# A change to a kernel

A Trainium2 kernel in raw Bass. Each change is traced through the code before it is run; then its result is given, and at the end why.

## The inputs

From the reference program:

~~~python
D_MODEL = 4096
BATCH = 1
SEQ = 256
DEPTH = 1
D_MIX = D_MODEL
W_CONV = D_MIX // 2
CONV_GROUPS = 16
CONV_K = 3
N_HEADS = 16
HEAD_DIM = (D_MIX - W_CONV) // N_HEADS
N_KV = 4
GQA = N_HEADS // N_KV
W_ATT = N_HEADS * HEAD_DIM
W_KV = N_KV * HEAD_DIM
L_CMP = 32
D_CMP = 16
L_SLC = 64
N_SEL = 16
N_LOCAL = 2
WIN = 512
Q_BLOCK = 128
SEL_Q_CHUNK = 32
N_BRANCH = 3
DEEPNORM_ALPHA = (2 * DEPTH) ** 0.25
DEEPNORM_BETA = (8 * DEPTH) ** -0.25
LN_EPS = 1e-5
NEG = -1e30
BIG = 1e9
SPLIT_SIZES = (W_CONV, W_CONV, W_CONV, W_CONV,
               W_ATT,
               W_KV, W_KV, W_KV, W_KV, W_KV, W_KV,
               W_ATT,
               N_HEADS * N_BRANCH)
N_IN = sum(SPLIT_SIZES)
kernel_name = "hymba_conv_nsa_deepnorm"
_drawn_inputs = setup_inputs
def setup_inputs(seed: int = 0) -> dict:
    key = jax.random.key(seed)
    ks = jax.random.split(key, 12)
    f32 = jnp.float32
    def nrm(k, shape, s):
        return jax.random.normal(k, shape, f32) * s
    return {
        "x": nrm(ks[0], (BATCH, SEQ, D_MODEL), 1.0),
        "w_in": nrm(ks[1], (DEPTH, D_MODEL, N_IN), D_MODEL ** -0.5),
        "conv_w": nrm(ks[2], (DEPTH, CONV_K, W_CONV), CONV_K ** -0.5),
        "cmp_pos_k": nrm(ks[3], (DEPTH, L_CMP, HEAD_DIM), 0.2),
        "cmp_w1_k": nrm(ks[4], (DEPTH, L_CMP * HEAD_DIM, HEAD_DIM), (L_CMP * HEAD_DIM) ** -0.5),
        "cmp_w2_k": nrm(ks[5], (DEPTH, HEAD_DIM, HEAD_DIM), HEAD_DIM ** -0.5),
        "cmp_pos_v": nrm(ks[6], (DEPTH, L_CMP, HEAD_DIM), 0.2),
        "cmp_w1_v": nrm(ks[7], (DEPTH, L_CMP * HEAD_DIM, HEAD_DIM), (L_CMP * HEAD_DIM) ** -0.5),
        "cmp_w2_v": nrm(ks[8], (DEPTH, HEAD_DIM, HEAD_DIM), HEAD_DIM ** -0.5),
        "w_out": nrm(ks[9], (DEPTH, D_MIX, D_MODEL), D_MIX ** -0.5 * DEEPNORM_BETA),
        "ln_g": 1.0 + nrm(ks[10], (DEPTH, D_MODEL), 0.02),
        "ln_b": nrm(ks[11], (DEPTH, D_MODEL), 0.02),
    }
def setup_inputs(seed=0):
    import zlib
    import numpy as np
    out = dict(_drawn_inputs(seed))
    spreads = {}
    factors = {'cmp_pos_k': 8.0,
     'cmp_w1_k': 5.151,
     'cmp_w2_k': 5.103,
     'cmp_pos_v': 5.001,
     'ln_g': 2.853,
     'ln_b': 2.87}
    for name, (base, spread) in spreads.items():
        noise = np.random.default_rng([zlib.crc32(name.encode()), seed]).standard_normal(out[name].shape)
        drawn = base * np.exp(spread * noise) if base else spread * noise
        out[name] = __import__('jax').numpy.asarray(drawn.astype(out[name].dtype))
    for name, factor in factors.items():
        out[name] = (out[name] * factor).astype(out[name].dtype)
    return out
~~~

## The kernel

This version passes the check below. Parts that the changes do not touch are left out, as marked.

~~~python
from contextlib import ExitStack
import numpy as np
import concourse.bass as bass
from concourse import mybir
F32 = mybir.dt.float32
F32R = mybir.dt.float32r
BF16 = mybir.dt.bfloat16
ALU = mybir.AluOpType
ACT = mybir.ActivationFunctionType
AX = mybir.AxisListType
P = 128
D = 4096
T = 256
TT = T // P
KT = D // P
W = 512
WC = 2048
HD = 128
NKV = 4
GQA = 4
WKV = NKV * HD
LC, DC = 32, 16
NC = T // DC - LC // DC + 1
SCALE = float(HD) ** -0.5
ALPHA = 2.0 ** 0.25
EPS = 1e-5
NEG = -1e30
C_H, C_BG, C_CG, C_ZC, C_Q = (WC * i for i in range(5))
C_KCMP = 5 * WC
C_VCMP = C_KCMP + WKV
C_KV = C_VCMP + WKV
C_ZA = C_KV + 4 * WKV
C_GATE = C_ZA + WC
NG = 48
GK = 2
GC = KT // GK
RING = 4
AHEAD = RING - 1
MLP_K = GC + 10
GATE0 = 2 * GC + 4
MLP_V = GATE0 + 3
PRO = GATE0 + 8
XP = GC
XA = 2
XS = 8
CH = 7
TURN = CH * GC
OUT0 = PRO + NKV * TURN
NOUT = D // W
LAST = OUT0 + NOUT * GC
assert TURN % RING == 0 and GC % RING == 0
ZA, KV, Q, H, CG, ZC, BG = range(CH)
PAIR = (1, 0, 1, 0, 1, 0, 2)
I_S, I_T, I_V, PERIOD = 57, 60, 65, 10
I_U = CH * GC - 15
TQ = 32
NQ = P // TQ
CP = 16
COLS = {ZA: C_ZA, Q: C_Q, H: C_H, CG: C_CG, ZC: C_ZC, BG: C_BG}
FIN = TT * NOUT
FIN_P = (1, 4, 6)
NP, NV = len(FIN_P), NOUT - len(FIN_P)
FB = 6
STORES = ((0, 2, 1, 3, 4, 5, 6, 7), (0, 2, 3, 1, 5, 4, 7, 6))
LOW = 32
RA = LOW + 2
def by_pool(i):
    return i % NOUT in FIN_P
def finished(i):
    return sum(1 for k in range(i + 1) if by_pool(k) == by_pool(i))
class Signal:
    def __init__(self, sem, per=0, before=0):
        self.sem, self.per, self.before = sem, per, before
    def at(self, g, k):
        return g * self.per + (self.before + k)
def chunk_done(g, c):
    return g * TURN + (PRO + GC * (c + 1))
def landed_at(n, g=0, per=TURN):
    first, twice = PRO + KV * GC, GC // RING
    if n >= OUT0:
        extra, again = NKV * twice, 0
    else:
        extra, again = min(max((n - first) // RING + 1, 0), twice), twice
    return g * (16 * (per // RING + again)) + 16 * (n // RING + 1 + extra)
def build(nc, x, w_in, conv_w, pos_k, w1_k, w2_k, pos_v, w1_v, w2_v, w_out, ln_g, ln_b, out):
# ... lines 86 to 88 left out
    with ExitStack() as ctx:
        top = [(nc.sbuf_base + 31) // 32 * 32]
        def region(kib):
            at = top[0]
            top[0] += int(kib * 1024)
            return at
        def place(name, shape, dt, at):
            return nc.alloc_sbuf_tensor_at(name, shape, dt, offset=at)
        def own(name, shape, dt):
            size = int(np.prod(shape[1:])) * (2 if dt == BF16 else 4)
            return place(name, shape, dt, region((size + 31) // 32 * 32 / 1024))
        r_x = region(64)
        xt_hi = place("xt_hi", [P, KT, T], F32R, r_x)
        xt_lo = place("xt_lo", [P, KT, T], F32R, r_x + 32 * 1024)
# ... lines 103 to 111 left out
        raw = [own(f"raw{i}", [P, GK * W], F32) for i in range(RING)]
        parts = [own(f"parts{i}", [P, 2, GK * W], F32R) for i in range(RING)]
        w_hi, w_lo = ([w[:, i, :] for w in parts] for i in range(2))
# ... lines 115 to 123 left out
        q_lo = place("q_lo", [P, GQA, T], F32R, r_q)
        q_hi = own("q_hi", [P, GQA, T], F32R)
        z_t = own("z_t", [P, GQA, T], F32)
        r_prob = top[0]
        prob = own("prob", [P, 2, 3, P], F32)
        p_t = own("p_t", [P, 2, 3, P], F32)
        pc_t = own("pc_t", [P, T], F32)
        conv = place("conv", [P, 4, T], F32, r_prob)
        att = own("att", [P, T], F32)
        ident = own("ident", [P, P], F32)
        causal = own("causal", [P, P], F32)
        c_neg = own("c_neg", [P, TT, NC], F32)
        c_ok = own("c_ok", [P, TT, NC], F32)
        taps = own("taps", [P, 3, 16], F32)
        taps_g = own("taps_g", [P, 3, 4], F32)
        gates = own("gates", [P, TT, NG], F32)
        gates_g = own("gates_g", [P, TT, GQA * 3], F32)
        kc = own("kc", [P, NKV, DC], F32)
        vc = own("vc", [P, NKV, HD], F32)
        vc_g = own("vc_g", [P, HD], F32)
        sc = own("sc", [P, TT, NC], F32)
        ec = own("ec", [P, TT, TQ], F32)
        c_max = own("c_max", [P, TT], F32)
        s_max = own("s_max", [P, TT, 2], F32)
        s_neg = own("s_neg", [P, TT, 2], F32)
        s_sum = own("s_sum", [P, TT, 3], F32)
# ... lines 150 to 170 left out
        bank = [ctx.enter_context(nc.psum_tensor(f"bank{i}", [P, W], F32)) for i in range(8)]
        def sem(name):
            return ctx.enter_context(nc.semaphore(name))
        landed = [sem(f"landed{i}") for i in range(RING)]
        s_hi = sem("s_hi")
        s_lo = sem("s_lo")
# ... lines 177 to 184 left out
        a_ps, a_h, a_l = sem("a_ps"), sem("a_h"), sem("a_l")
        a_pad = sem("a_pad")
        ec_0 = sem("ec_0")
        hid_4_in, hid_ps, hid_in = sem("hid_4_in"), sem("hid_ps"), sem("hid_in")
        gate_t_in, gates_ps, gates_in = sem("gate_t_in"), sem("gates_ps"), sem("gates_in")
        kc_ps, kc_in, vc_ps, vc_in = sem("kc_ps"), sem("kc_in"), sem("vc_ps"), sem("vc_in")
        group_in = Signal(sem("group_in"), 5)
        g_tok = Signal(sem("g_tok"), 2)
        g_in = Signal(sem("g_in"), 1)
        y_in = Signal(sem("y_in"), 2)
        y_hi = Signal(sem("y_hi"), 2)
        y_lo = Signal(sem("y_lo"), 2)
        za_tok = Signal(sem("za_tok"), 2)
# ... lines 198 to 205 left out
        mask_v = Signal(sem("mask_v"), 5 * GQA)
        mx_v = Signal(sem("mx_v"), 4 * GQA)
        neg_v = Signal(sem("neg_v"), 2 * GQA)
        exp_in = Signal(sem("exp_in"), GQA)
        rcp_v = Signal(sem("rcp_v"), 3 * GQA)
        p_in = Signal(sem("p_in"), 2 * GQA)
        pt_in = Signal(sem("pt_in"), GQA)
        o_ps = Signal(sem("o_ps"), GQA)
        o_in = Signal(sem("o_in"), GQA)
        o_hi = Signal(sem("o_hi"), GQA)
        o_lo = Signal(sem("o_lo"), GQA)
        h_tok = Signal(sem("h_tok"), 2)
        u_tok = Signal(sem("u_tok"), 2)
# ... lines 219 to 240 left out
        def as_f32(ap):
            return ap.bitcast(F32)
        def a_block(i, part, b):
            h, g0 = b // 2, b % 2 * 2
            src = bank[4 + b][:, :].rearrange("p (g t) -> p g t", g=2)
            return a_t[:, i, h, part, g0:g0 + 2, 0:T - h * DC], src[:, :, h * DC:T]
        def scores_of(t, b):
            if t == 0:
                at = b * (CP + P) + CP
                return bank[4][:, at:at + P]
            return bank[5][:, CP:CP + T] if b == 0 else bank[7][:, 0:T]
        @block.sync
        def _(sp):
            def load(slot, src, shape):
                k, c = shape
                dst = raw[slot][:, 0:k * c].rearrange("p (k c) -> p k c", k=k)
                sp.dma_start(dst, src).then_inc(landed[slot], 16)
            def rows(w, r0, n, c0, width):
                return w[bass.ds(r0, n * P), bass.ds(c0, width)].rearrange("(k p) c -> p k c", p=P)
# ... lines 260 to 272 left out
            def x_piece(q):
                cols = slice(q * D // XP, (q + 1) * D // XP)
                sp.dma_start(x_tok[:, :, cols], x[:, cols].rearrange("(t p) c -> p t c", p=P)
                             ).then_inc(x_in[q % XS], 16)
# ... lines 277 to 316 left out
        def _(pool):
# ... lines 318 to 338 left out
            for i in range(2):
                for part in range(2):
                    pool.memset(as_f32(a_t[:, i, 1, part, :, T - DC:T]), 0.0).then_inc(a_pad, 1)
            for half in range(2):
                pool.wait_ge(s_const, 4 + half)
                pool.affine_select(out=fold[:, :], in_=fold[:, :], compare_op=ALU.not_equal, fill=1.0,
                                   base=-half * (P // 2), pattern=[[-1, P // 2]], channel_multiplier=1
                                   ).then_inc(s_const, 1)
            pool.wait_ge(kc_in, 1)
            pool.wait_ge(vc_in, 1)
            pool.wait_ge(gates_in, 1)
            pool.wait_ge(taps_in, 1)
            with pool.Fori(0, NKV) as g:
                pool.wait_ge(cv.sem, cv.at(g, 0))
                for dst, src in ((keys[:, 0, 0:CP], kc[:, bass.ds(g, 1), :]),
                                 (keys[:, 1, 0:CP], kc[:, bass.ds(g, 1), :]),
                                 (vc_g[0:NC, :], vc[0:NC, bass.ds(g, 1), :])):
                    pool.tensor_copy(dst, src.rearrange("p a n -> p (a n)")).then_inc(group_in.sem, 1)
                pool.tensor_copy(taps_g[:, :, :], taps[:, :, bass.ds(g * 4, 4)]).then_inc(group_in.sem, 1)
                pool.tensor_copy(gates_g[:, :, :], gates[:, :, bass.ds(g * (3 * GQA), 3 * GQA)]
                                 ).then_inc(group_in.sem, 1)
            pool.wait_ge(s_used, OUT0)
            pool.dma_start(gamma[:, :], ln_g.to_broadcast([P, D])).then_inc(norm_in, 16)
            def residual(c0, b):
                pool.dma_start(x_res[b][:, :, :], x[:, bass.ds(c0, W)].rearrange("(t p) c -> p t c", p=P)
                               ).then_inc(res_in[b], 16)
            def times_gamma(c0, t):
                v = y[:, t, bass.ds(c0, W)]
                pool.tensor_tensor(v, v, gamma[:, bass.ds(c0, W)], ALU.mult).then_inc(y_gamma, 1)
            def affine_rows(half):
                cols = slice(half * D // 2, (half + 1) * D // 2)
                for row, n, src in ((0, 2, ln_g), (2, 1, ln_b), (LOW, 1, ln_g), (LOW + 1, 1, ln_b)):
                    pool.dma_start(affine_raw[row:row + n, :], src[:, cols].to_broadcast([n, D // 2])
                                   ).then_inc(affine_raw_in, 16)
# ... lines 373 to 395 left out
            for t in range(TT):
                pool.wait_ge(y_stat, 2 * NOUT - 1 + t)
                times_gamma((NOUT - 1) * W, t)
                for k in range(NP):
# ... lines 400 to 402 left out
                    v = y[:, t, FIN_P[k] * W:(FIN_P[k] + 1) * W]
                    pool.tensor_tensor(v, v, offset[:, k, :], ALU.add).then_inc(n_out_p, 1)
        @block.scalar
        def _(act):
            def split(n, g=0, per=TURN):
                s = n % RING
                act.wait_ge(landed[s], landed_at(n, g, per))
                if n >= RING:
                    act.wait_ge(s_used, g * per + (n - AHEAD))
                act.activation(w_hi[s][:, :], raw[s][:, :], ACT.Copy).then_inc(s_hi, 1)
            def x_high(q):
                act.wait_ge(xt_ps, q + 1)
                act.activation(xt_hi[:, GK * q:GK * (q + 1), :], bank[4 + q % 4][:, :].rearrange(
                    "p (k t) -> p k t", k=GK), ACT.Copy).then_inc(xt_h, 1)
            def a_high(i):
                for b in range(4):
                    act.wait_ge(a_ps, 4 * i + b + 1)
                    dst, src = a_block(i, 0, b)
                    act.activation(dst, src, ACT.Copy).then_inc(a_h, 1)
            for n in range(AHEAD):
                split(n)
                if n == 0:
                    x_high(0)
            for i in range(PRO):
# ... lines 427 to 436 left out
                split(i + AHEAD)
            act.wait_ge(s_used, PRO)
            act.activation(gate_t[:, :], bank[0][:, 0:T], ACT.Copy).then_inc(gate_t_in, 1)
            act.wait_ge(hid_ps, 2)
            act.activation(hid[:, 1].rearrange("p g n -> p (g n)"), bank[3][:, 0:64],
                           ACT.Silu).then_inc(hid_in, 1)
            act.wait_ge(gates_ps, 1)
            act.activation(gates[:, :, :], bank[1][:, 0:T].rearrange("p (t c) -> p t c", t=TT)[:, :, P - NG:P],
                           ACT.Sigmoid).then_inc(gates_in, 1)
            def evacuate(dst, func, c, g, done):
                act.wait_ge(s_used, chunk_done(g, c))
                for t in range(TT):
                    act.activation(dst[:, t, :], bank[2 * PAIR[c] + t][:, :], func
                                   ).then_inc(done.sem, 1)
            with act.Fori(0, NKV) as g:
                for i in range(TURN):
                    if i == 5:
                        for b in range(2):
                            act.wait_ge(y_in.sem, y_in.at(g, b + 1))
                            act.activation(mix_hi[:, bass.ds(g * 4 + (12 + 2 * b), 2), :],
                                           conv[:, 2 * b:2 * b + 2, :], ACT.Copy).then_inc(y_hi.sem, 1)
                    if i == GC * (ZA + 1):
                        act.wait_ge(cv.sem, cv.at(g, 0))
# ... lines 460 to 465 left out
                    for first, ready, src, dst, done in ((GC * (KV + 1) + 6, k_in, keys, keys_hi, k_hi),
                                                         (GC * (Q + 1) + 6, q_in, q_t, q_hi, q_h)):
                        if i == first:
                            act.wait_ge(ready.sem, ready.at(g, 1))
                            if src is keys:
                                act.wait_ge(group_in.sem, group_in.at(g, 5))
                            act.activation(dst[:, :, :], src[:, :, :], ACT.Copy).then_inc(done.sem, 1)
                    for r in range(GQA):
                        if i == I_S + PERIOD * r:
# ... lines 475 to 477 left out
                                for b in range(2):
                                    last = act.activation(
                                        prob[:, b, t:2 * t + 1, :].rearrange("p k c -> p (k c)"),
                                        scores_of(t, b), ACT.Exp, scale=SCALE, bias=s_neg[:, t, b:b + 1],
                                        accum_out=s_sum[:, t, b + 1:b + 2])
                            last.then_inc(exp_in.sem, 1)
                        if i == I_V + PERIOD * r:
                            act.wait_ge(o_in.sem, o_in.at(g, r + 1))
                            act.activation(mix_hi[:, bass.ds(g * 4 + r, 1), :].rearrange("p a t -> p (a t)"),
                                           att[:, :], ACT.Copy).then_inc(o_hi.sem, 1)
                    if i == GC * (H + 1):
                        act.wait_ge(q_in.sem, q_in.at(g, 1))
                        evacuate(tok_a, ACT.Copy, H, g, h_tok)
# ... lines 491 to 493 left out
            for i in range(GC):
                if i == 5:
                    for b in range(2):
                        act.wait_ge(y_in.sem, y_in.at(NKV, b + 1))
                        act.activation(mix_hi[:, KT - 4 + 2 * b:KT - 2 + 2 * b, :],
                                       conv[:, 2 * b:2 * b + 2, :], ACT.Copy).then_inc(y_hi.sem, 1)
                split(OUT0 + i + AHEAD)
            def affine_high(half):
                act.wait_ge(affine_raw_in, 64 * (half + 1))
                act.activation(affine[:, half * D // 2:(half + 1) * D // 2], affine_raw[:, :], ACT.Copy
                               ).then_inc(affine_hi, 1)
# ... lines 505 to 511 left out
            def deviation(t):
                act.wait_ge(mv_in, t + 1)
                act.activation(std[:, t:t + 1], mv[:, t, 1:2], ACT.Sqrt, bias=eps[:, :]).then_inc(std_in, 1)
            for t in range(TT):
                deviation(t)
                act.wait_ge(terms_ps, t + 1)
                act.activation(terms_t[:, t, :], bank[0][0:RA, 0:P], ACT.Copy).then_inc(terms_t_in, 1)
                for k in range(NP):
                    i = t * NOUT + FIN_P[k]
                    v = y[:, t, FIN_P[k] * W:(FIN_P[k] + 1) * W]
                    if k == 0:
                        act.wait_ge(y_gamma, 2 * NOUT - 2)
                        act.wait_ge(rstd_in, t + 1)
                    act.activation(v, v, ACT.Copy, scale=rstd[:, t:t + 1]).then_inc(scaled, 1)
                    act.wait_ge(offset_ps, i + 1)
                    if t:
                        act.wait_ge(n_out_p, (t - 1) * NP + k + 1)
                    act.activation(offset[:, k, :], bank[2 + i % FB][:, :], ACT.Copy
                                   ).then_inc(offset_in, 1)
        @block.vector
        def _(dve):
            def split(n, g=0, per=TURN, width=GK * W):
                s = n % RING
                dve.wait_ge(s_hi, g * per + (n + 1))
                dve.tensor_tensor(w_lo[s][:, 0:width], raw[s][:, 0:width], as_f32(w_hi[s][:, 0:width]),
                                  ALU.subtract).then_inc(s_lo, 1)
            def low(dst, src, high, done):
                dve.tensor_tensor(dst, src, as_f32(high), ALU.subtract).then_inc(done, 1)
            def x_low(q):
                dve.wait_ge(xt_h, q + 1)
                rows = slice(GK * q, GK * (q + 1))
                low(xt_lo[:, rows, :], bank[4 + q % 4][:, :].rearrange("p (k t) -> p k t", k=GK),
                    xt_hi[:, rows, :], xt_l)
            def a_low(i):
                for b in range(4):
                    dve.wait_ge(a_h, 4 * i + b + 1)
                    dst, src = a_block(i, 1, b)
                    low(dst, src, a_block(i, 0, b)[0], a_l)
            def a_tokens(i):
                for t in range(TT):
                    dve.wait_ge(s_used, (GC, GATE0)[i])
                    for h in range(2):
                        last = dve.tensor_tensor(
                            a_tok[:, i, h, t, :].rearrange("p (g d) -> p g d", g=NKV),
                            bank[2 * i + t][:, :].rearrange("p (g d) -> p g d", g=NKV),
                            pos_sb[:, i, h:h + 1, :].to_broadcast([P, NKV, HD]), ALU.add)
                        last.then_inc(a_in, 1)
            dve.memset(conv[:, :, :], 0.0).then_inc(cv.sem, 1)
            for t in range(TT):
                dve.memset(tok_b[:, t, :], 0.0).then_inc(zc_tok.sem, 1)
            dve.memset(ec[:, :, :], 0.0).then_inc(ec_0, 1)
            for n in range(AHEAD):
                split(n)
                if n == 0:
                    x_low(0)
            for i in range(PRO):
                if i < XP - 1:
                    x_low(i + 1)
# ... lines 570 to 589 left out
                    a_low(1)
                if i == MLP_V + 4:
                    dve.wait_ge(s_used, i)
                    dve.tensor_copy(hid_4[:, 1].rearrange("p l e -> p (l e)"), bank[2][:, 0:2 * HD]
                                    ).then_inc(hid_4_in, 1)
                split(i + AHEAD)
            dve.wait_ge(vc_ps, 1)
            dve.tensor_copy(vc[0:NC, :, :], bank[7][0:NC, :].rearrange("p (g d) -> p g d", g=NKV)
                            ).then_inc(vc_in, 1)
            def gate(g):
                dve.wait_ge(s_used, chunk_done(g, -1))
                dve.wait_ge(zc_tok.sem, zc_tok.at(g, 0))
                for t in range(TT):
                    dve.tensor_tensor(tok_b[:, t, :], bank[4 + t][:, :], tok_b[:, t, :], ALU.mult
                                      ).then_inc(g_tok.sem, 1)
            def quarter(a):
                return slice(TQ * a, TQ * (a + 1))
            def features(dst, src, a):
                for c in range(NQ):
                    last = dve.transpose(
                        dst[quarter(c)].rearrange("p f (t n) -> p t f n", t=TT)[:, :, :, quarter(a)],
                        src[quarter(a)][:, :, :, quarter(c)])
                return last
            def blocks_of(tok):
                return tok[:, :, :].rearrange("p t (f c) -> p t f c", c=P)
            def conv_gate(g, a):
                if a == 0:
                    dve.wait_ge(g_tok.sem, g_tok.at(g, 2))
                last = features(q_t, blocks_of(tok_b), a)
                if a == NQ - 1:
                    last.then_inc(g_in.sem, 1)
            def conv_out(g):
                dve.wait_ge(cv.sem, cv.at(g, 0))
                dve.wait_ge(g_in.sem, g_in.at(g, 1))
                for b in range(2):
                    v = conv[:, 2 * b:2 * b + 2, :]
                    dve.tensor_tensor(v, q_t[:, 2 * b:2 * b + 2, :], v, ALU.mult).then_inc(y_in.sem, 1)
            def conv_low(g, block0):
                for b in range(2):
                    dve.wait_ge(y_hi.sem, y_hi.at(g, b + 1))
                    at = bass.ds(block0 + 2 * b, 2)
                    low(mix_lo[:, at, :], conv[:, 2 * b:2 * b + 2, :], mix_hi[:, at, :], y_lo.sem)
            with dve.Fori(0, NKV) as g:
                for i in range(TURN):
# ... lines 634 to 658 left out
                    for r in range(GQA):
# ... lines 660 to 705 left out
                                last.then_inc(p_in.sem, 1)
                        a = i - (I_T + PERIOD * r)
                        if a == 0:
                            dve.wait_ge(ec_0, 1)
                            dve.wait_ge(p_in.sem, p_in.at(g, 2 * r + 2))
                        if 0 <= a < NQ:
                            dve.transpose(pc_t[0:TQ].rearrange("p (t n) -> p t n", t=TT)[:, :, quarter(a)],
                                          ec[quarter(a)])
                            for c in range(NQ):
                                last = dve.transpose(
                                    p_t[quarter(c)].rearrange("p b k n -> p (b k) n")[:, :, quarter(a)],
                                    prob[quarter(a)].rearrange("p b k n -> p (b k) n")[:, :, quarter(c)])
                        if a == NQ - 1:
                            last.then_inc(pt_in.sem, 1)
                        if i == I_V + PERIOD * r:
                            dve.wait_ge(o_ps.sem, o_ps.at(g, r + 1))
                            dve.wait_ge(z_in.sem, z_in.at(g, 1))
                            dve.tensor_tensor(att[:, :], bank[6][:, 0:T], z_t[:, r, :], ALU.mult
                                              ).then_inc(o_in.sem, 1)
                        if i == I_V + PERIOD * r + 1:
                            dve.wait_ge(o_hi.sem, o_hi.at(g, r + 1))
# ... lines 727 to 756 left out
            def tile_sums(c, b, t):
                dve.scalar_tensor_tensor(out=y[:, t, bass.ds(c * W, W)], in0=x_res[b][:, t, :],
                                         scalar=ALPHA, in1=bank[2 * (1 - b) + t][:, :],
                                         op0=ALU.mult, op1=ALU.add).then_inc(y_sum, 1)
            def tile_stats(c, t, sums):
                dve.wait_ge(y_sum, sums)
                st = stats[:, t, bass.ds(c, 1), :].rearrange("p a s -> p (a s)")
                dve.bn_stats(st, y[:, t, bass.ds(c * W, W)]).then_inc(y_stat, 1)
            def chunk_sums(c, b, loads, done, before):
                dve.wait_ge(s_used, done)
                dve.wait_ge(res_in[b], loads)
                for t in range(TT):
                    tile_sums(c, b, t)
                for t in range(TT):
                    tile_stats(c, t, before + (t + 1))
# ... lines 772 to 783 left out
            def affine_low(half):
                v = affine[LOW:RA, half * D // 2:(half + 1) * D // 2]
                dve.wait_ge(affine_hi, half + 1)
                low(v, affine_raw[LOW:RA, :], v, affine_lo)
# ... lines 788 to 799 left out
            def mean_var(t):
                tile_sums(NOUT - 1, 1, t)
                tile_stats(NOUT - 1, t, 4 + 2 * (NOUT - 1) + t + 1)
                dve.wait_ge(y_stat, 2 * NOUT - 1 + t)
                dve.bn_aggr(mv[:, t, :], stats[:, t, :, :].rearrange("p c s -> p (c s)")
                            ).then_inc(mv_in, 1)
            def scale_shift(t):
                dve.wait_ge(std_in, t + 1)
                dve.reciprocal(rstd[:, t:t + 1], std[:, t:t + 1]).then_inc(rstd_in, 1)
                dve.wait_ge(rstd_in, t + 1)
                for dst, n in ((shift[:, t:t + 1], 1), (terms[:, t, 0:RA:LOW].bitcast(F32R), 2)):
                    dve.scalar_tensor_tensor(out=dst, in0=mv[:, t, 0:1].to_broadcast([P, n]), scalar=-1.0,
                                             in1=rstd[:, t:t + 1].to_broadcast([P, n]),
                                             op0=ALU.mult, op1=ALU.mult).then_inc(shift_in, 1)
                dve.wait_ge(shift_in, 2 * t + 2)
                dve.tensor_tensor(terms[:, t, 1:2], shift[:, t:t + 1], terms[:, t, 0:1], ALU.subtract
                                  ).then_inc(terms_in, 1)
            def finish(i):
                t, c = divmod(i, NOUT)
                v = y[:, t, c * W:(c + 1) * W]
                dve.wait_ge(y_gamma, 2 * NOUT - 2 if c < NOUT - 1 else 2 * NOUT - 1 + t)
                dve.wait_ge(offset_ps, i + 1)
                dve.scalar_tensor_tensor(out=v, in0=v, scalar=rstd[:, t:t + 1], in1=bank[2 + i % FB][:, :],
                                         op0=ALU.mult, op1=ALU.add).then_inc(n_out_v, 1)
# ... lines 824 to 837 left out
        def _(pe):
            def granule(n, hi, lo, k0, pair, first, last, rows=range(GK), tokens=range(TT)):
                s = n % RING
                for k in rows:
                    wh, wl = w_hi[s][:, k * W:(k + 1) * W], w_lo[s][:, k * W:(k + 1) * W]
                    for t in tokens:
                        xh, xl = (m[:, k0 + k, t * P:(t + 1) * P] for m in (hi, lo))
                        acc = bank[2 * pair + t][:, :]
                        pe.matmul(acc, xh, wl, start=first and k == 0, stop=False)
                        pe.matmul(acc, xh, wh, start=False, stop=False)
                        mm = pe.matmul(acc, xl, wh, start=False, stop=last and k == GK - 1)
                return mm
            def transpose(dst, src):
                rows = src.shape[0]
                return pe.transpose(dst, src, ident[0:rows, 0:rows])
            def x_transposes(q):
                pe.wait_ge(x_in[q % XS], 16 * (q // XS + 1))
                if q >= 4:
                    pe.wait_ge(xt_l, q - 3)
                for k in range(GK):
                    for t in range(TT):
                        kt = GK * q + k
                        last = transpose(bank[4 + q % 4][:, k * T + t * P:k * T + (t + 1) * P],
                                         x_tok[:, t, kt * P:(kt + 1) * P])
                last.then_inc(xt_ps, 1)
# ... lines 863 to 876 left out
            def chunk_granules(base, g, per, hi, lo, pair, steps):
                for j in range(GC):
                    steps(j)
                    n = base + j
                    if base == GC and n >= MLP_K:
                        n += 4
                    pe.wait_ge(s_lo, g * per + (n + 1))
                    granule(n, hi, lo, GK * j, pair, j == 0, j == GC - 1).then_inc(s_used, 1)
            pe.wait_ge(s_const, 1)
            x_transposes(0)
            def chunk0_steps(j):
                if j < XP - 1:
                    x_transposes(j + 1)
                pe.wait_ge(xt_l, j + 1)
            def mlp(i, j, acc):
                n = (MLP_K, MLP_V)[i] + j
                pe.wait_ge(s_lo, n + 1)
                pe.wait_ge(a_l, 4 * i + 4)
                for k in range(8):
                    h, at = divmod(8 * j + k, DC)
                    tokens = a_t[:, i, h].rearrange("p l g t -> p l (g t)")[:, :, at:NKV * T:DC]
                    mm = pe.matmul(acc.rearrange("p (l e) -> p l e", l=2), tokens,
                                   parts[n % RING][:, :, k * HD:(k + 1) * HD],
                                   start=j == 0 and k == 0, stop=j == 3 and k == 7)
                mm.then_inc(s_used, 1)
            def sum_parts(i, acc):
                pe.wait_ge(hid_4_in, i + 1)
                pe.matmul(acc, hid_4[:, i, 0, :], fold[:, :], start=True, stop=False)
                pe.matmul(acc, hid_4[:, i, 1, :], fold[:, :], start=False, stop=True).then_inc(hid_ps, 1)
            def chunk1_steps(j):
                i = GC + j + (4 if j >= MLP_K - GC else 0)
# ... lines 908 to 920 left out
                if i == MLP_K + 8:
                    pe.wait_ge(hid_in, 1)
                    pe.matmul(bank[1][:, 384:448], w2_sb[:, 0, :], hid[:, 0].rearrange("p g n -> p (g n)"),
                              start=True, stop=True).then_inc(kc_ps, 1)
            def gate_granule(n):
                pe.wait_ge(s_lo, n + 1)
                j = n - GATE0 - (4 if n >= MLP_V else 0)
                for k in range(8):
                    wh, wl = (m[n % RING][:, k * P:(k + 1) * P] for m in (w_hi, w_lo))
                    xh, xl = (m[:, 8 * j + k, :] for m in (xt_hi, xt_lo))
                    acc = bank[0][:, 0:T]
                    pe.matmul(acc, wh, xl, start=j == 0 and k == 0, stop=False)
                    pe.matmul(acc, wh, xh, start=False, stop=False)
                    mm = pe.matmul(acc, wl, xh, start=False, stop=j == 3 and k == 7)
                mm.then_inc(s_used, 1)
            chunk_granules(0, 0, 0, xt_hi, xt_lo, 0, chunk0_steps)
            chunk_granules(GC, 0, 0, xt_hi, xt_lo, 1, chunk1_steps)
            gate_granule(GATE0)
            a_transposes(1)
            gate_granule(GATE0 + 1)
# ... lines 941 to 946 left out
            for t in range(TT):
                last = transpose(bank[1][:, t * P:(t + 1) * P], gate_t[:, t * P:(t + 1) * P])
            last.then_inc(gates_ps, 1)
            pe.wait_ge(hid_in, 2)
            for g in range(NKV):
                mm = pe.matmul(bank[7][0:NC, g * HD:(g + 1) * HD], hid[:, 1, g, 0:NC], w2_sb[:, 1, :],
                               start=True, stop=True)
            mm.then_inc(vc_ps, 1)
            def group_steps(g, i):
                if i == 0:
                    pe.wait_ge(cv.sem, cv.at(g, 0))
                if i == GC * KV:
                    pe.wait_ge(gates_in, 1)
                    pe.wait_ge(zc_tok.sem, zc_tok.at(g, 0))
                if i == GC * Q:
# ... lines 962 to 965 left out
                    pe.wait_ge(q_tok.sem, q_tok.at(g, 2))
                for r in range(GQA):
                    if i == I_S + PERIOD * r:
                        if r:
                            pe.wait_ge(exp_in.sem, exp_in.at(g, r))
                        else:
                            pe.wait_ge(g_tok.sem, g_tok.at(g, 2))
                            pe.wait_ge(k_lo.sem, k_lo.at(g, 1))
                            pe.wait_ge(q_l.sem, q_l.at(g, 1))
                        first = bank[4][:, 0:2 * (CP + P)].rearrange("p (b k) -> p b k", b=2)
                        for t, acc, at in ((0, first, (slice(0, 2), slice(0, CP + P))),
                                           (1, bank[5][:, 0:CP + T], (0, slice(0, CP + T))),
                                           (1, bank[7][:, 0:T], (1, slice(CP, CP + T)))):
# ... lines 979 to 981 left out
                            pe.matmul(acc, qh, kh, start=False, stop=False)
                            mm = pe.matmul(acc, ql, kh, start=False, stop=True)
                            if at[0] != 0:
                                mm.then_inc(s_ps.sem, 1)
                    if i == I_V + PERIOD * r:
                        pe.wait_ge(pt_in.sem, pt_in.at(g, r + 1))
                        if r:
                            pe.wait_ge(o_in.sem, o_in.at(g, r))
                        acc = bank[6][:, 0:T]
                        pe.matmul(acc, vc_g[0:NC, :], pc_t[0:NC, :], start=True, stop=False)
                        for b in range(2):
                            v = tok_b[:, :, (2 * b + 1) * P:(2 * b + 2) * P]
                            pe.matmul(acc, v[:, 0, :], p_t[:, b, 0:2, :].rearrange("p k n -> p (k n)"),
                                      start=False, stop=False)
                            mm = pe.matmul(acc[:, P:T], v[:, 1, :], p_t[:, b, 2, :], start=False, stop=b == 1)
                        mm.then_inc(o_ps.sem, 1)
                if i == GC * ZC:
                    pe.wait_ge(h_tok.sem, h_tok.at(g, 2))
                if i == GC * BG:
                    pe.wait_ge(exp_in.sem, exp_in.at(g, GQA))
            pe.wait_ge(vc_in, 1)
            with pe.Fori(0, NKV) as g:
                for c in range(CH):
                    chunk_granules(PRO + c * GC, g, TURN, xt_hi, xt_lo, PAIR[c],
                                   lambda j, c=c: group_steps(g, c * GC + j))
            def first_steps(j):
                if j == 0:
                    pe.wait_ge(cv.sem, cv.at(NKV, 0))
                if j == 14:
                    pe.wait_ge(y_lo.sem, y_lo.at(NKV, 2))
            def second_steps(j):
                if j == 0:
                    pe.wait_ge(zc_tok.sem, zc_tok.at(NKV, 0))
            def no_steps(j):
                pass
# ... lines 1017 to 1029 left out
            def last_granule(j, rows, t):
                return granule(LAST - GC + j, mix_hi, mix_lo, GK * j, 0, False, j == GC - 1, rows, (t,))
            def terms_transpose(t):
                pe.wait_ge(terms_in, t + 1)
                if t:
                    pe.wait_ge(terms_t_in, t)
                transpose(bank[0][0:RA, 0:P], terms[:, t, :]).then_inc(terms_ps, 1)
            def offsets(blocks):
                for i in blocks:
                    t, c = divmod(i, NOUT)
                    if i >= FB:
                        if by_pool(i - FB):
                            pe.wait_ge(offset_in, finished(i - FB))
                        else:
                            pe.wait_ge(n_out_v, finished(i - FB))
                    pe.matmul(bank[2 + i % FB][:, :], terms_t[:, t, :], affine[:, c * W:(c + 1) * W],
                              start=True, stop=True).then_inc(offset_ps, 1)
# ... lines 1047 to 1067 left out
NAMES = ["x", "w_in", "conv_w", "cmp_pos_k", "cmp_w1_k", "cmp_w2_k", "cmp_pos_v", "cmp_w1_v",
         "cmp_w2_v", "w_out", "ln_g", "ln_b"]
def kernel(**inputs):
# ... lines 1071 to 1074 left out
    for name in NAMES:
        a = np.ascontiguousarray(inputs[name])
        arrays[f"in_{name}"] = a
        args.append(nc.dram_tensor(f"in_{name}", a.shape, mybir.dt.from_np(a.dtype),
                                   kind="ExternalInput").ap())
    o = nc.dram_tensor("out_y", (1, T, D), F32, kind="ExternalOutput").ap()
# ... lines 1081 to 1083 left out
~~~

## The check

Each version is built for the chip and then run in the instruction-level simulator with its race detector on. The run must end, and the outputs must be finite and agree with the reference within bounds. A version can fail by a data race, a semaphore race, a deadlock, NaN or inf, wrong values, a read of memory that it has not written, or a refusal by the build. The simulator fills memory that was never written with NaN and refuses most reads of bytes that still belong to an earlier tile.

## Change 1, to the kernel above

~~~diff
--- before.py
+++ after.py
@@ -32,6 +32,7 @@
 C_ZA = C_KV + 4 * WKV
 C_GATE = C_ZA + WC
 NG = 48
+GW = P // 2
 GK = 2
 GC = KT // GK
 RING = 4
@@ -51,7 +52,7 @@
 assert TURN % RING == 0 and GC % RING == 0
 ZA, KV, Q, H, CG, ZC, BG = range(CH)
 PAIR = (1, 0, 1, 0, 1, 0, 2)
-I_S, I_T, I_V, PERIOD = 57, 60, 65, 10
+I_S, I_T, I_V, PERIOD = 57, 60, 66, 10
 I_U = CH * GC - 15
 TQ = 32
 NQ = P // TQ
@@ -68,6 +69,8 @@
     return i % NOUT in FIN_P
 def finished(i):
     return sum(1 for k in range(i + 1) if by_pool(k) == by_pool(i))
+def is_gate(n):
+    return GATE0 <= n < MLP_V or MLP_V + 4 <= n < PRO
 class Signal:
     def __init__(self, sem, per=0, before=0):
         self.sem, self.per, self.before = sem, per, before
@@ -127,7 +130,8 @@
         r_prob = top[0]
         prob = own("prob", [P, 2, 3, P], F32)
         p_t = own("p_t", [P, 2, 3, P], F32)
-        pc_t = own("pc_t", [P, T], F32)
+        pc_s = own("pc_s", [P, T], F32R)
+        pc_t = place("pc_t", [P, T], F32, top[0] - T * 4)
         conv = place("conv", [P, 4, T], F32, r_prob)
         att = own("att", [P, T], F32)
         ident = own("ident", [P, P], F32)
@@ -139,8 +143,8 @@
         gates = own("gates", [P, TT, NG], F32)
         gates_g = own("gates_g", [P, TT, GQA * 3], F32)
         kc = own("kc", [P, NKV, DC], F32)
-        vc = own("vc", [P, NKV, HD], F32)
-        vc_g = own("vc_g", [P, HD], F32)
+        vc = own("vc", [P, NKV, HD], F32R)
+        vc_g = own("vc_g", [P, HD], F32R)
         sc = own("sc", [P, TT, NC], F32)
         ec = own("ec", [P, TT, TQ], F32)
         c_max = own("c_max", [P, TT], F32)
@@ -188,6 +192,8 @@
         hid_4_in, hid_ps, hid_in = sem("hid_4_in"), sem("hid_ps"), sem("hid_in")
         gate_t_in, gates_ps, gates_in = sem("gate_t_in"), sem("gates_ps"), sem("gates_in")
         kc_ps, kc_in, vc_ps, vc_in = sem("kc_ps"), sem("kc_in"), sem("vc_ps"), sem("vc_in")
+        vc_0, vc_h = sem("vc_0"), sem("vc_h")
+        gate_sum_1, gate_sum = sem("gate_sum_1"), sem("gate_sum")
         group_in = Signal(sem("group_in"), 5)
         g_tok = Signal(sem("g_tok"), 2)
         g_in = Signal(sem("g_in"), 1)
@@ -209,6 +215,7 @@
         exp_in = Signal(sem("exp_in"), GQA)
         rcp_v = Signal(sem("rcp_v"), 3 * GQA)
         p_in = Signal(sem("p_in"), 2 * GQA)
+        pc_h, pc_l = Signal(sem("pc_h"), 2 * GQA), Signal(sem("pc_l"), GQA)
         pt_in = Signal(sem("pt_in"), GQA)
         o_ps = Signal(sem("o_ps"), GQA)
         o_in = Signal(sem("o_in"), GQA)
@@ -346,13 +353,14 @@
                                    ).then_inc(s_const, 1)
             pool.wait_ge(kc_in, 1)
             pool.wait_ge(vc_in, 1)
+            pool.wait_ge(vc_h, 2)
             pool.wait_ge(gates_in, 1)
             pool.wait_ge(taps_in, 1)
             with pool.Fori(0, NKV) as g:
                 pool.wait_ge(cv.sem, cv.at(g, 0))
                 for dst, src in ((keys[:, 0, 0:CP], kc[:, bass.ds(g, 1), :]),
                                  (keys[:, 1, 0:CP], kc[:, bass.ds(g, 1), :]),
-                                 (vc_g[0:NC, :], vc[0:NC, bass.ds(g, 1), :])):
+                                 (vc_g[0:3 * TQ, :], vc[0:3 * TQ, bass.ds(g, 1), :])):
                     pool.tensor_copy(dst, src.rearrange("p a n -> p (a n)")).then_inc(group_in.sem, 1)
                 pool.tensor_copy(taps_g[:, :, :], taps[:, :, bass.ds(g * 4, 4)]).then_inc(group_in.sem, 1)
                 pool.tensor_copy(gates_g[:, :, :], gates[:, :, bass.ds(g * (3 * GQA), 3 * GQA)]
@@ -409,7 +417,11 @@
                 act.wait_ge(landed[s], landed_at(n, g, per))
                 if n >= RING:
                     act.wait_ge(s_used, g * per + (n - AHEAD))
-                act.activation(w_hi[s][:, :], raw[s][:, :], ACT.Copy).then_inc(s_hi, 1)
+                if is_gate(n):
+                    dst, src = (m[s][:, :].rearrange("p (k c) -> p k c", c=P) for m in (w_hi, raw))
+                    act.activation(dst[:, :, 0:GW], src[:, :, P - GW:P], ACT.Copy).then_inc(s_hi, 1)
+                else:
+                    act.activation(w_hi[s][:, :], raw[s][:, :], ACT.Copy).then_inc(s_hi, 1)
             def x_high(q):
                 act.wait_ge(xt_ps, q + 1)
                 act.activation(xt_hi[:, GK * q:GK * (q + 1), :], bank[4 + q % 4][:, :].rearrange(
@@ -440,9 +452,13 @@
             act.wait_ge(hid_ps, 2)
             act.activation(hid[:, 1].rearrange("p g n -> p (g n)"), bank[3][:, 0:64],
                            ACT.Silu).then_inc(hid_in, 1)
-            act.wait_ge(gates_ps, 1)
-            act.activation(gates[:, :, :], bank[1][:, 0:T].rearrange("p (t c) -> p t c", t=TT)[:, :, P - NG:P],
-                           ACT.Sigmoid).then_inc(gates_in, 1)
+            act.wait_ge(gate_sum, 1)
+            act.activation(gates[:, :, :], gates[:, :, :], ACT.Sigmoid).then_inc(gates_in, 1)
+            act.wait_ge(vc_ps, 1)
+            act.wait_ge(vc_0, 1)
+            for row in (0, 2 * TQ):
+                act.activation(vc[row:row + NC, :, :], bank[7][0:NC, :].rearrange("p (g d) -> p g d", g=NKV),
+                               ACT.Copy).then_inc(vc_h, 1)
             def evacuate(dst, func, c, g, done):
                 act.wait_ge(s_used, chunk_done(g, c))
                 for t in range(TT):
@@ -481,6 +497,11 @@
                                         scores_of(t, b), ACT.Exp, scale=SCALE, bias=s_neg[:, t, b:b + 1],
                                         accum_out=s_sum[:, t, b + 1:b + 2])
                             last.then_inc(exp_in.sem, 1)
+                        if i == I_T + PERIOD * r + NQ:
+                            act.wait_ge(pt_in.sem, pt_in.at(g, r + 1))
+                            for row in (0, TQ):
+                                act.activation(pc_s[row:row + TQ, :], pc_t[2 * TQ:3 * TQ, :], ACT.Copy
+                                               ).then_inc(pc_h.sem, 1)
                         if i == I_V + PERIOD * r:
                             act.wait_ge(o_in.sem, o_in.at(g, r + 1))
                             act.activation(mix_hi[:, bass.ds(g * 4 + r, 1), :].rearrange("p a t -> p (a t)"),
@@ -530,13 +551,17 @@
                                    ).then_inc(offset_in, 1)
         @block.vector
         def _(dve):
+            def low(dst, src, high, done):
+                dve.tensor_tensor(dst, src, as_f32(high), ALU.subtract).then_inc(done, 1)
             def split(n, g=0, per=TURN, width=GK * W):
                 s = n % RING
                 dve.wait_ge(s_hi, g * per + (n + 1))
+                if is_gate(n):
+                    dst, src = (m[s][:, :].rearrange("p (k c) -> p k c", c=P) for m in (w_hi, raw))
+                    low(dst[:, :, GW:P], src[:, :, P - GW:P], dst[:, :, 0:GW], s_lo)
+                    return
                 dve.tensor_tensor(w_lo[s][:, 0:width], raw[s][:, 0:width], as_f32(w_hi[s][:, 0:width]),
                                   ALU.subtract).then_inc(s_lo, 1)
-            def low(dst, src, high, done):
-                dve.tensor_tensor(dst, src, as_f32(high), ALU.subtract).then_inc(done, 1)
             def x_low(q):
                 dve.wait_ge(xt_h, q + 1)
                 rows = slice(GK * q, GK * (q + 1))
@@ -560,6 +585,7 @@
             for t in range(TT):
                 dve.memset(tok_b[:, t, :], 0.0).then_inc(zc_tok.sem, 1)
             dve.memset(ec[:, :, :], 0.0).then_inc(ec_0, 1)
+            dve.memset(as_f32(vc[:, :, :]), 0.0).then_inc(vc_0, 1)
             for n in range(AHEAD):
                 split(n)
                 if n == 0:
@@ -593,9 +619,15 @@
                     dve.tensor_copy(hid_4[:, 1].rearrange("p l e -> p (l e)"), bank[2][:, 0:2 * HD]
                                     ).then_inc(hid_4_in, 1)
                 split(i + AHEAD)
-            dve.wait_ge(vc_ps, 1)
-            dve.tensor_copy(vc[0:NC, :, :], bank[7][0:NC, :].rearrange("p (g d) -> p g d", g=NKV)
-                            ).then_inc(vc_in, 1)
+            dve.wait_ge(gates_ps, 1)
+            logits = bank[1][:, 0:T].rearrange("p (t c) -> p t c", t=TT)
+            dve.tensor_copy(gates[:, :, :], logits[:, :, GW - NG:GW]).then_inc(gate_sum_1, 1)
+            dve.wait_ge(gate_sum_1, 1)
+            dve.tensor_tensor(gates[:, :, :], logits[:, :, P - NG:P], gates[:, :, :], ALU.add
+                              ).then_inc(gate_sum, 1)
+            dve.wait_ge(vc_h, 1)
+            src = bank[7][0:NC, :].rearrange("p (g d) -> p g d", g=NKV)
+            low(vc[TQ:TQ + NC, :, :], src, vc[0:NC, :, :], vc_in)
             def gate(g):
                 dve.wait_ge(s_used, chunk_done(g, -1))
                 dve.wait_ge(zc_tok.sem, zc_tok.at(g, 0))
@@ -709,7 +741,7 @@
                             dve.wait_ge(ec_0, 1)
                             dve.wait_ge(p_in.sem, p_in.at(g, 2 * r + 2))
                         if 0 <= a < NQ:
-                            dve.transpose(pc_t[0:TQ].rearrange("p (t n) -> p t n", t=TT)[:, :, quarter(a)],
+                            dve.transpose(pc_t[2 * TQ:3 * TQ].rearrange("p (t n) -> p t n", t=TT)[:, :, quarter(a)],
                                           ec[quarter(a)])
                             for c in range(NQ):
                                 last = dve.transpose(
@@ -717,6 +749,10 @@
                                     prob[quarter(a)].rearrange("p b k n -> p (b k) n")[:, :, quarter(c)])
                         if a == NQ - 1:
                             last.then_inc(pt_in.sem, 1)
+                        if i == I_T + PERIOD * r + NQ:
+                            rows = slice(2 * TQ, 3 * TQ)
+                            dve.wait_ge(pc_h.sem, pc_h.at(g, 2 * r + 2))
+                            low(pc_s[rows, :], pc_t[rows, :], pc_s[0:TQ, :], pc_l.sem)
                         if i == I_V + PERIOD * r:
                             dve.wait_ge(o_ps.sem, o_ps.at(g, r + 1))
                             dve.wait_ge(z_in.sem, z_in.at(g, 1))
@@ -926,12 +962,10 @@
                 pe.wait_ge(s_lo, n + 1)
                 j = n - GATE0 - (4 if n >= MLP_V else 0)
                 for k in range(8):
-                    wh, wl = (m[n % RING][:, k * P:(k + 1) * P] for m in (w_hi, w_lo))
-                    xh, xl = (m[:, 8 * j + k, :] for m in (xt_hi, xt_lo))
-                    acc = bank[0][:, 0:T]
-                    pe.matmul(acc, wh, xl, start=j == 0 and k == 0, stop=False)
-                    pe.matmul(acc, wh, xh, start=False, stop=False)
-                    mm = pe.matmul(acc, wl, xh, start=False, stop=j == 3 and k == 7)
+                    for m in (xt_lo, xt_hi):
+                        mm = pe.matmul(bank[0][:, 0:T], w_hi[n % RING][:, k * P:(k + 1) * P], m[:, 8 * j + k, :],
+                                       start=j == 0 and k == 0 and m is xt_lo,
+                                       stop=j == 3 and k == 7 and m is xt_hi)
                 mm.then_inc(s_used, 1)
             chunk_granules(0, 0, 0, xt_hi, xt_lo, 0, chunk0_steps)
             chunk_granules(GC, 0, 0, xt_hi, xt_lo, 1, chunk1_steps)
@@ -969,6 +1003,8 @@
                         if r:
                             pe.wait_ge(exp_in.sem, exp_in.at(g, r))
                         else:
+                            pe.wait_ge(vc_in, 1)
+                            pe.wait_ge(vc_h, 2)
                             pe.wait_ge(g_tok.sem, g_tok.at(g, 2))
                             pe.wait_ge(k_lo.sem, k_lo.at(g, 1))
                             pe.wait_ge(q_l.sem, q_l.at(g, 1))
@@ -985,10 +1021,11 @@
                                 mm.then_inc(s_ps.sem, 1)
                     if i == I_V + PERIOD * r:
                         pe.wait_ge(pt_in.sem, pt_in.at(g, r + 1))
+                        pe.wait_ge(pc_l.sem, pc_l.at(g, r + 1))
                         if r:
                             pe.wait_ge(o_in.sem, o_in.at(g, r))
                         acc = bank[6][:, 0:T]
-                        pe.matmul(acc, vc_g[0:NC, :], pc_t[0:NC, :], start=True, stop=False)
+                        pe.matmul(acc, vc_g[0:3 * TQ, :], pc_s[0:3 * TQ, :], start=True, stop=False)
                         for b in range(2):
                             v = tok_b[:, :, (2 * b + 1) * P:(2 * b + 2) * P]
                             pe.matmul(acc, v[:, 0, :], p_t[:, b, 0:2, :].rearrange("p k n -> p (k n)"),
@@ -999,7 +1036,6 @@
                     pe.wait_ge(h_tok.sem, h_tok.at(g, 2))
                 if i == GC * BG:
                     pe.wait_ge(exp_in.sem, exp_in.at(g, GQA))
-            pe.wait_ge(vc_in, 1)
             with pe.Fori(0, NKV) as g:
                 for c in range(CH):
                     chunk_granules(PRO + c * GC, g, TURN, xt_hi, xt_lo, PAIR[c],
~~~

### Trace

1. The diff, hunk by hunk.
- `GW = 64` is added, `I_V` goes from 65 to 66, and `is_gate(n)` is added.
- `pc_s` [P, T] F32R becomes the owned buffer, with `pc_t` (F32) placed at `top[0] - T * 4`.
- `vc` and `vc_g` become F32R.
- New semaphores are `vc_0`, `vc_h`, `gate_sum_1`, `gate_sum`, `pc_h` (8 per turn) and `pc_l` (4 per turn).
- Pool gains `vc_h >= 2` and copies 96 rows of `vc`.
- Scalar `split` gets a gate form. Sigmoid works in place on `gates`, `vc` high is written at rows 0 and 64 from bank 7, and `pc_s` high at rows 0 and 32.
- Vector `split` gets a gate form writing low parts into `w_hi`. `vc` is cleared, the gate halves are summed from bank 1, `vc` low goes to row 32, the `pc_t` transposes go to rows 64:96, and a `low` is added for `pc_s`.
- Tensor gate granules use two matmuls per k, the `vc` waits move to `I_S`, `pc_l` is waited on, and the context matmul contracts 96 rows.

2. Gate granules. `GC` = 16, `GATE0` = 36, `MLP_V` = 39 and `PRO` = 44, so `is_gate` holds for n = 36, 37, 38 and 43. `gate_granule` gives these j = 0, 1, 2 and 43 - 36 - 4 = 3. Each slot has 1024 columns, which is 8 blocks of 128. High values of source columns 64:128 go to 0:64 and low values to 64:128. The 48 wanted columns 80:128 land at 16:64 (`GW - NG:GW`) and 80:128 (`P - NG:P`), which are the two slices the Vector code sums. With moving operands low and high, all four products are covered. The start flag is set once, at n = 36, k = 0.

3. Could Scalar overwrite `w_hi[s]` while Vector still writes its low half there? Scalar waits `s_used` for granule n - 4. That count comes from matmuls that waited `s_lo`, so Vector's write is already complete. Closed by `pe.wait_ge(s_lo, n + 1)`.

4. Gate sum. Vector waits `gates_ps`, copies bank 1 columns to `gates`, waits `gate_sum_1`, then adds with one PSUM input and one SBUF input, both starting at partition 0. Scalar waits `gate_sum`, applies Sigmoid and increments `gates_in`. The tensor engine's next bank-1 writes are in chunk KV, behind `pe.wait_ge(gates_in, 1)` at i = 16. That wait covers the Vector reads too, through `gate_sum`.

5. Does the prologue block? Vector waits `gates_ps`, which needs `gate_t`. Scalar writes `gate_t` before it waits `gate_sum`. The tensor engine's `vc` products need `hid_in` 2, also incremented by Scalar before `gate_sum`. Scalar then waits `vc_ps` and writes `vc` high, and Vector waits `vc_h >= 1`. The chain runs one way in the printed lines. Lines 941 to 946 are left out.

6. `vc` bytes. `NC` = 15. Vector clears all 128 rows (`vc_0`), Scalar writes rows 0:15 and 64:79, and Vector writes 32:47. `low(vc[TQ:TQ + NC...], src, vc[0:NC...], vc_in)` has one PSUM input and one SBUF input, so the rule about two SBUF inputs is not involved. Pool waits `vc_in` 1 and `vc_h` 2 before copying rows 0:96, so every byte it reads is written and ordered.

7. Bank 7 in that same place: Vector waits only `vc_h >= 1`, while Scalar's second activation (row 64) still reads `bank[7][0:NC, :]`. Both engines may therefore read one bank and quadrant together. The Trainium skill's PSUM page says that any two engines on one bank and quadrant collide, two reads included. This is a real suspicion of a bank conflict, although the bytes are only read. Whether the check reports two readers is not shown, so it stays possible. The tensor engine's first bank-7 write is at i = 57, behind `vc_in` and `vc_h >= 2`, so moving the wait opens nothing there in the printed lines.

8. `pc_t` and `pc_s` share an address: the region is 256 * 4 = 1024 bytes, and `top[0] - T * 4` is its start. Rows 64:96 receive the `ec` transposes at a = 0..3. `ec` is [P, TT, 32] and was cleared, so its unused columns are written. For r = 0 these are i = 60..63. At i = 64 Scalar waits `pt_in` = 1 and copies rows 64:96 to rows 0:32 and 32:64 (`pc_h` = 2). Vector then waits `pc_h` = 2 and does the `low`. At i = 66 the tensor engine waits `pc_l` = 1. The three groups give high×high, high×low and low×high, which is the intended sum over 96 written rows.

9. Reuse for r = 1: the transposes start at i = 70. Vector has by then passed i = 66, where `dve.wait_ge(o_ps.sem, o_ps.at(g, r + 1))` shows that the matmul has read `pc_s`. Scalar's rewrite at i = 74 follows `pt_in` = 2, behind the same wait. For r = 3, g = 0, the values are `pt_in` 4, `pc_h` 8 and `pc_l` 4. The next turn starts from these by `Signal.at`.

10. Is the new Vector `low` legal? The line is `low(pc_s[rows, :], pc_t[rows, :], pc_s[0:TQ, :], pc_l.sem)` with `rows = slice(64, 96)`. It expands to `dve.tensor_tensor(dst, src, as_f32(high), ALU.subtract)`. in0 is `pc_t` at partition 64 and in1 is `pc_s` at partition 0. Both were allocated in SBUF through `place` and `own`, and neither is PSUM. The bitcast does not alter the partition.

11. The Trainium skill's VectorE page states that the compiler back end compares the start partitions of the SBUF inputs of `tensor_tensor` and refuses the instruction with NCC_IBIR297 when they differ. Here 64 differs from 0, for every r and on every schedule. The output's place at 64 does not help, since the comparison is between the inputs. On silicon such an instruction can also hang a later one.

12. Do neighbouring uses keep within that rule? `low(v, affine_raw[LOW:RA, :], v, affine_lo)` has both inputs at partition 32, with `ln_g` and `ln_b` loaded a second time at rows 32 and 33 for it. The gate `split` has both inputs at partition 0. The `pc_s` line is the only printed one with SBUF inputs in different quadrants. The Scalar copies have one tensor input each and may move between partitions.

13. Remaining: the context matmul takes `vc_g[0:96]` and `pc_s[0:96]`, both F32R and both starting at partition 0. SBUF does not grow through `pc_s`, which replaces `pc_t` byte for byte.

14. Weighing: the bank-7 overlap of step 7 would matter only when the kernel runs. The operand mismatch of step 10 is fixed in the instruction and is met when the kernel is built, before any run. The forecast is that the build refuses the `pc_s` subtraction for SBUF inputs at partitions 64 and 0.

Verdict before the run: the build refuses it (chance of passing: 8 in 100).

### Result

The version failed with a data race.

~~~text
PsumBankConflict: PSUM bank conflict (core 0): DVE READ(bank7) and the earlier Activation READ(bank7) both use PSUM bank 7, partitions 0-31, and nothing orders them: the earlier instruction is Activation instruction #77 and engine DVE is only synchronized with Activation instructions through #76.
Prior Instruction I-1298 : ACT Activation out=[dt.float32r@vc_91_set+32768:[[512, 15], [1, 512]]] in=[dt.float32@bank7_set:[[512, 15], [1, 512]], 0, 1, 0] func=ActivationFunctionType.Copy  update:S[vc_h]++1
Current Instruction I-2479 : DVE TensorTensor wait:S[vc_h]>=1 out=[dt.float32r@vc_91_set+16384:[[512, 15], [1, 512]]] in=[dt.float32@bank7_set:[[512, 15], [1, 512]], dt.float32@vc_91_set:[[512, 15], [1, 512]]] op=AluOpType.subtract  update:S[vc_in]++1
~~~

## Trying a fix

Step 7 found this: the conflict is Vector's `low` into `vc` (I-2479) against Scalar's row-64 copy (I-1298), instruction #77; `vc_h` 1 synchronizes only through #76. Vector must count both copies, so its wait needs 2. No other printed wait has this slip.

~~~diff
--- before.py
+++ after.py
@@ -626,5 +626,5 @@
             dve.tensor_tensor(gates[:, :, :], logits[:, :, P - NG:P], gates[:, :, :], ALU.add
                               ).then_inc(gate_sum, 1)
-            dve.wait_ge(vc_h, 1)
+            dve.wait_ge(vc_h, 2)
             src = bank[7][0:NC, :].rearrange("p (g d) -> p g d", g=NKV)
             low(vc[TQ:TQ + NC, :, :], src, vc[0:NC, :, :], vc_in)
~~~

Both Scalar copies finish reading bank 7 before the subtraction starts. They need only `vc_ps` and `vc_0`, and Vector's `vc_0` clear comes much earlier, so the larger count closes no cycle. Steps 10 and 11 remain the main risk: the `pc_s` subtraction has inputs at partitions 64 and 0. This version nevertheless reached the simulator, so a refusal there looks unlikely. The later `I_V` against left-out lines is a smaller risk. Chance of passing: 85 in 100.

The patched version passed the check.

The run confirms that waiting for both copies cures the fault under this check, though the patched version was not run on a chip. The forecast's "They need only `vc_ps` and `vc_0`" is false: `act.wait_ge(gate_sum, 1)` stands before both copies. Vector increments `gate_sum` before its `vc_h` wait, so no cycle closes.

## Why change 1 failed

The Trainium skill's PSUM page decides the case: two engines on one bank and quadrant must be ordered, reads against reads included. Before the change Vector alone read the `vc` products in bank 7, behind `vc_ps`, so no second reader existed. A chip would be harmed if the two reads overlapped: the page measured `PSUM_COLLISION` and wrong data for a ScalarE read with a VectorE read.

The trace in hindsight. Step 7 had the right pair and the right reason, but left it "possible" because "Whether the check reports two readers is not shown". Scalar increments `vc_h` twice and Vector waits for a count of 1, so the order is missing on every schedule.

Step 10 describes the operands and step 11 the VectorE page's rule correctly, but step 14 and the verdict went wrong. They took NCC_IBIR297 for a refusal that this check's build makes. The failing version was built and run, and the patched version still holds `low(pc_s[rows, :], pc_t[rows, :], pc_s[0:TQ, :], pc_l.sem)`, with inputs at partitions 64 and 0. The result shows only that this check's build did not refuse the line. It does not settle whether neuronx-cc's back end or the chip accepts it.

To carry over. When two engines use one PSUM bank and quadrant, even only to read, check that every access of the one is ordered before or after every access of the other. An engine that is ordered after several reads only by its wait on the semaphore that each of them increments must wait for the count of the last of them.
